# A change to a kernel

A Trainium2 kernel in raw Bass. Each change is traced through the code before it is run; then its result is given, and at the end why.

## The inputs

From the reference program:

~~~python
D_MODEL = 2048
BATCH = 1
SEQ = 256
DEPTH = 1
CHUNK = 64
N_META = 16
SSD_D_INNER = 2048
SSD_HEADDIM = 64
SSD_HEADS = SSD_D_INNER // SSD_HEADDIM
SSD_GROUPS = 8
SSD_STATE = 128
SSD_CONV = 4
SSD_XBC = SSD_D_INNER + 2 * SSD_GROUPS * SSD_STATE
CF_WIDTH = 2048
CF_CONV = 31
PEER_HEADS = 8
PEER_NKEYS = 128
PEER_EXPERTS = PEER_NKEYS * PEER_NKEYS
PEER_DKEY = 256
PEER_TOPK = 16
PEER_BLOCK = 128
OFF_Z = SSD_D_INNER
OFF_XBC = OFF_Z + SSD_XBC
OFF_DT = OFF_XBC + SSD_HEADS
OFF_CF = OFF_DT + 2 * CF_WIDTH
IN_COLS = OFF_CF + 2 * D_MODEL
LN_EPS = 1e-5
DN_ALPHA = (2.0 * DEPTH) ** 0.25
DN_BETA = (8.0 * DEPTH) ** -0.25
kernel_name = "hybrid_ssd_conformer_peer_block"
_drawn_inputs = setup_inputs
def setup_inputs(seed: int = 0) -> dict:
    key = jax.random.key(seed)
    ks = jax.random.split(key, 26)
    f32 = jnp.float32
    nrm = lambda k, shp, sc: jax.random.normal(k, shp, f32) * sc
    dt0 = jnp.exp(jax.random.uniform(ks[6], (DEPTH, SSD_HEADS), f32) * (math.log(0.1) - math.log(0.001)) + math.log(0.001))
    return {
        "x": nrm(ks[0], (BATCH, SEQ, D_MODEL), 1.0),
        "meta": nrm(ks[1], (N_META, D_MODEL), 1.0),
        "ln0_g": 1.0 + nrm(ks[2], (D_MODEL,), 0.02),
        "ln0_b": nrm(ks[3], (D_MODEL,), 0.02),
        "w_in": nrm(ks[4], (DEPTH, D_MODEL, IN_COLS), D_MODEL ** -0.5),
        "ssd_conv_w": nrm(ks[5], (DEPTH, SSD_CONV, SSD_XBC), SSD_CONV ** -0.5),
        "ssd_conv_b": nrm(ks[7], (DEPTH, SSD_XBC), 0.01),
        "ssd_dt_bias": dt0 + jnp.log(-jnp.expm1(-dt0)),
        "ssd_a_log": jnp.log(jax.random.uniform(ks[8], (DEPTH, SSD_HEADS), f32, 1.0, 16.0)),
        "ssd_d": 1.0 + nrm(ks[9], (DEPTH, SSD_HEADS), 0.1),
        "ssd_norm_w": 1.0 + nrm(ks[10], (DEPTH, SSD_D_INNER), 0.02),
        "ssd_out": nrm(ks[11], (DEPTH, SSD_D_INNER, D_MODEL), SSD_D_INNER ** -0.5),
        "cf_dw_w": nrm(ks[12], (DEPTH, CF_CONV, CF_WIDTH), CF_CONV ** -0.5),
        "cf_dw_b": nrm(ks[13], (DEPTH, CF_WIDTH), 0.01),
        "cf_ln_g": 1.0 + nrm(ks[14], (DEPTH, CF_WIDTH), 0.02),
        "cf_ln_b": nrm(ks[15], (DEPTH, CF_WIDTH), 0.02),
        "cf_out": nrm(ks[16], (DEPTH, CF_WIDTH, D_MODEL), CF_WIDTH ** -0.5),
        "w_o": nrm(ks[17], (DEPTH, D_MODEL, D_MODEL), DN_BETA * D_MODEL ** -0.5),
        "ln1_g": 1.0 + nrm(ks[18], (DEPTH, D_MODEL), 0.02),
        "ln1_b": nrm(ks[19], (DEPTH, D_MODEL), 0.02),
        "peer_wq": nrm(ks[20], (DEPTH, D_MODEL, PEER_HEADS * PEER_DKEY), D_MODEL ** -0.5),
        "peer_keys": nrm(ks[21], (DEPTH, 2, PEER_HEADS, PEER_NKEYS, PEER_DKEY // 2), (PEER_DKEY // 2) ** -0.5),
        "peer_u": nrm(ks[22], (DEPTH, PEER_EXPERTS, D_MODEL), D_MODEL ** -0.5),
        "peer_v": nrm(ks[23], (DEPTH, PEER_EXPERTS, D_MODEL), DN_BETA),
        "ln2_g": 1.0 + nrm(ks[24], (DEPTH, D_MODEL), 0.02),
        "ln2_b": nrm(ks[25], (DEPTH, D_MODEL), 0.02),
    }
def setup_inputs(seed=0):
    import zlib
    import numpy as np
    out = dict(_drawn_inputs(seed))
    spreads = {}
    factors = {'ssd_conv_b': 3.233,
     'ssd_norm_w': 2.884,
     'cf_dw_b': 3.59,
     'cf_ln_g': 3.374,
     'cf_ln_b': 3.373,
     'ln2_g': 2.84,
     'ln2_b': 2.73}
    for name, (base, spread) in spreads.items():
        noise = np.random.default_rng([zlib.crc32(name.encode()), seed]).standard_normal(out[name].shape)
        drawn = base * np.exp(spread * noise) if base else spread * noise
        out[name] = __import__('jax').numpy.asarray(drawn.astype(out[name].dtype))
    for name, factor in factors.items():
        out[name] = (out[name] * factor).astype(out[name].dtype)
    return out
~~~

## The kernel

This version passes the check below. Parts that the changes do not touch are left out, as marked.

~~~python
from contextlib import ExitStack
import concourse.bass as bass
from concourse import mybir
from concourse.alu_op_type import AluOpType as ALU
ACT = mybir.ActivationFunctionType
AX = mybir.AxisListType
F32 = mybir.dt.float32
U32 = mybir.dt.uint32
F32R = mybir.dt.float32r
P = 128
D = 2048
SEQ, META = 256, 16
L = META + SEQ
KT = D // P
SW = 256
NS = D // SW
GROUPS, HEADS, HPG, HD = 8, 32, 4, 64
KC, KF = 4, 31
# ... lines 19 to 27 left out
NT = SEQ // P
EPS = 1e-5
ALPHA = 2.0 ** 0.25
LOW = -3.0e38
UNITS = 4
KU = KT // UNITS
S_GROUP = 1
S_SSD = S_GROUP + 5 * GROUPS
S_CF = S_SSD + 2 * NS
S_WO = S_CF + 2 * NS
# ... lines 38 to 41 left out
LN_X, LN_META, LN_H1, LN_OUT = 0, 2, 3, 5
def build(nc, A, out):
    ds = bass.ds
# ... lines 45 to 47 left out
    with ExitStack() as ctx:
        def sb(name, shape, dt=F32):
            return ctx.enter_context(nc.sbuf_tensor(name, shape, dt))
# ... lines 51 to 54 left out
        def sem(name):
            return ctx.enter_context(nc.semaphore(name))
        mem_a, c_split = arena("mem_a", "c_split")
        mem_b, ym_split = arena("mem_b", "ym_split")
        h_split = sb("h_split", [P, 2, KT, L], F32R)
        rows = sb("rows", [P, NT, D])
        gain = sb("gain", [P, 2, D])
# ... lines 62 to 69 left out
        rinv = sb("rinv", [P, 2, SEQ])
        ident = sb("ident", [P, P])
# ... lines 72 to 77 left out
        pcol = sb("pcol", [P, 96])
        convw = sb("convw", [P, KC, 32])
        cfw = sb("cfw", [P, 4 * 124])
        dcol = sb("dcol", [P, KT])
        head = sb("head", [HEADS, 4])
        cs = sb("cs", [HEADS, L])
# ... lines 84 to 89 stand in the diff
        def f32(ap):
            return ap.bitcast(F32)
        scr = mem_a[:, 0:12 * L].rearrange("p (a b) -> p a b", b=L)
        xin, acc, xg = scr[:, 0:4, :], scr[:, 4:8, :], scr[:, 8:12, :]
        hsm = [scr[0:HEADS, i, :] for i in range(12)]
        vraw = mem_a[:, 3264:3808].rearrange("p (a b) -> p a b", a=2)
        gsig = mem_a[:, 3808:4352].rearrange("p (a b) -> p a b", a=2)
# ... lines 97 to 100 left out
        meta_t = mem_a[0:META, 5888:5888 + D]
# ... lines 102 to 112 left out
        cT = gflat.rearrange("p (a b) -> p a b", a=KT)
        csq = mem_a[:, 0:KT * SEQ].rearrange("p (a b) -> p a b", a=KT)
        res = [v, v2]
# ... lines 116 to 140 left out
        ps = ctx.enter_context(nc.psum_tensor("ps", [P, 8, 512], F32))
        T0, T1, T2, T3 = (ps[:, 4 + i, :] for i in range(4))
        x_loaded = [sem(f"x_loaded{i}") for i in range(NT)]
        meta_loaded, gain_loaded, param_loaded, keys_loaded = (sem(n) for n in (
            "meta_loaded", "gain_loaded", "param_loaded", "keys_loaded"))
        raw_loaded = [sem(f"raw_loaded{i}") for i in range(UNITS)]
        c_cols_loaded = [sem(f"c_cols_loaded{i}") for i in range(UNITS)]
        hi_ready, lo_ready, unit_done = sem("hi_ready"), sem("lo_ready"), sem("unit_done")
        u_loaded = [sem(f"u_loaded{i}") for i in range(UB)]
        v_loaded = [sem(f"v_loaded{i}") for i in range(UB)]
        const_step, const_ready = sem("const_step"), sem("const_ready")
        vec_step, gated = sem("vec_step"), sem("gated")
        var_ready, sd_done, ln_done = sem("var_ready"), sem("sd_done"), sem("ln_done")
        turned, turned_hi, turned_lo = sem("turned"), sem("turned_hi"), sem("turned_lo")
        rel_ready, w_ready, tabs_ready = sem("rel_ready"), sem("w_ready"), sem("tabs_ready")
        x1_ready, ex_ready, alog_ready, ecl_ready = (sem(n) for n in ("x1_ready", "ex_ready", "alog_ready", "ecl_ready"))
        tabs_done, tabs_copied, proj_copied = sem("tabs_done"), sem("tabs_copied"), sem("proj_copied")
        r_ready, csb_done, seg_ready, ecs_ready, exp_ready = (sem(n) for n in (
            "r_ready", "csb_done", "seg_ready", "ecs_ready", "exp_ready"))
        conv_ready, xg_ready, xpose_done, score_done = (sem(n) for n in (
            "conv_ready", "xg_ready", "xpose_done", "score_done"))
        xtm_ready, btm_ready, mt_ready, state_done, s_ready = (sem(n) for n in (
# ... lines 163 to 168 stand in the diff
            "c_ready"))
        m_ready = sem("m_ready")
        res_ready, res_turned, res_copied = sem("res_ready"), sem("res_turned"), sem("res_copied")
        q_copied, sc_done, sc_copied, topk_done = (sem(n) for n in ("q_copied", "sc_done", "sc_copied", "topk_done"))
        gexp_in, topk_step, weight_step = sem("gexp_in"), sem("topk_step"), sem("weight_step")
        ix_staged, u_used, v_used, gelu_ready, wgt_ready, diag_ready = (sem(n) for n in (
            "ix_staged", "u_used", "v_used", "gelu_ready", "wgt_ready", "diag_ready"))
        stored, waited = sem("stored"), sem("waited")
        block = ctx.enter_context(nc.Block())
        TURN_X = 3
        TURN_META = TURN_X + 4 * NT
# ... lines 180 to 185 left out
        def slab_done(eng, s):
            eng.wait_ge(unit_done, s * UNITS + UNITS)
# ... lines 188 to 204 left out
        def _(sp):
# ... lines 206 to 259 left out
            sp.wait_ge(c_ready, 4)
            load_gain(A["ln1_g"][0], A["ln1_b"][0])
            slab_done(sp, S_WO - 1)
            sp.dma_start(keyrow, A["peer_keys"][0].rearrange("s h n k -> n (s h) k")).then_inc(keys_loaded, 16)
            with sp.Fori(0, NS) as i:
                load(i + S_WQ, wq, i * SW)
# ... lines 266 to 274 stand in the diff
            pool.memset(causal[:, :], 1.0).then_inc(const_step, 1)
            pool.memset(ones[:, :], 1.0).then_inc(const_ready, 1)
            pool.memset(avg[:, :], 1.0 / D).then_inc(const_ready, 1)
            pool.memset(zero[:, :], 0.0).then_inc(const_ready, 1)
# ... lines 279 to 286 left out
            def low_parts(s, mine=range(UNITS)):
                for q in mine:
                    pool.wait_ge(hi_ready, s * UNITS + (q + 1))
                    pool.tensor_tensor(wlo[q][:, :, :], raw[q][:, :, :], f32(whi[q][:, :, :]), ALU.subtract).then_inc(
# ... lines 291 to 313 left out
        def _(pe):
            def turn(i, sources, waits=()):
                for s, n in waits:
                    pe.wait_ge(s, n)
                if i >= 4:
                    pe.wait_ge(turned_hi, i - 3)
                    if i - 4 in WITH_LO:
                        pe.wait_ge(turned_lo, WITH_LO.index(i - 4) + 1)
                at = 0
                for src in sources:
                    n = src.shape[0]
                    last = pe.transpose(ps[0:src.shape[1], 4 + i % 4, at:at + n], src, ident[0:n, 0:n])
                    at += n
                last.then_inc(turned, 1)
            def unit(s, q, bank0, act, tiles=2):
                pe.wait_ge(lo_ready, s * UNITS + (q + 1))
                for u in range(tiles):
                    for kk in range(KU):
                        k = q * KU + kk
                        hi, lo = act(k)
                        o = ps[:, bank0 + u, 0:hi.shape[-1]]
                        w_hi = whi[q][:, kk, u * P:(u + 1) * P]
                        w_lo = wlo[q][:, kk, u * P:(u + 1) * P]
                        pe.matmul(o, w_hi, hi, start=(k == 0), stop=False)
                        pe.matmul(o, w_hi, lo, start=False, stop=False)
                        last = pe.matmul(o, w_lo, hi, start=False, stop=(k == KT - 1))
                last.then_inc(unit_done, 1)
            def product(s, bank0, act, tiles=2):
                for q in range(UNITS):
                    unit(s, q, bank0, act, tiles)
            def split(tensor, a, b):
                return lambda k: (tensor[:, 0, k, a:b], tensor[:, 1, k, a:b])
            h_all, h_seq = split(h_split, 0, L), split(h_split, META, L)
            turn(0, [prow], [(const_ready, 7), (param_loaded, 16 * 14)])
            turn(1, [convrow])
            turn(2, [cfrow[:, a, :] for a in range(4)])
# ... lines 350 to 360 stand in the diff
                a, b = CHUNKS[c]
# ... lines 362 to 374 stand in the diff
                          start=True, stop=True).then_inc(csb_done, 1)
                pe.wait_ge(proj_copied, g * 5 + 6)
                product(g * 5 + (S_GROUP + 2), 0, h_all)
                pe.wait_ge(xg_ready, g * 4 + 4)
                for c in range(2):
                    for u in range(2):
                        a, b = CHUNKS[1 + c]
                        pe.transpose(T2[:, (2 * c + u) * P:(2 * c + u + 1) * P], xg[:, u, a:b], ident[:, :])
                pe.transpose(T3[:, 0:P], xg[:, 2, META:META + P], ident[:, :])
                pe.transpose(T3[0:META, P:2 * P], xg[:, 2, 0:META], ident[:, :])
# ... lines 385 to 403 stand in the diff
                    for c in range(2):
                        for r in range(2):
                            hh = 2 * u + r
                            o = ps[HD * r:HD * r + HD, 5, (2 * u + c) * P:(2 * u + c + 1) * P]
# ... lines 408 to 411 left out
                pe.wait_ge(proj_copied, g * 5 + 9)
                product(g * 5 + (S_GROUP + 4), 2, h_all)
                pe.wait_ge(sq_ready, g + 1)
# ... lines 415 to 430 stand in the diff
            last.then_inc(mean_done, 1)
            mix_pair(2, 0, S_SSD, y_act)
            pe.wait_ge(csq_ready, 1)
            for k in range(KT):
                last = pe.matmul(T1[:, 0:SEQ], avg[:, :], csq[:, k, :], start=(k == 0), stop=(k == KT - 1))
# ... lines 436 to 467 stand in the diff
                pe.wait_ge(q_copied, h + 2)
                pe.wait_ge(sc_copied, h + 1)
                for t in range(NT):
# ... lines 471 to 477 left out
            pe.nop().then_inc(sc_done, 2)
# ... lines 479 to 510 left out
        def _(act):
# ... lines 512 to 516 left out
            def high_parts(s, units=range(UNITS), bc=None):
                for q in units:
                    act.wait_ge(raw_loaded[q], s * 16 + 16)
                    if bc is not None:
                        act.wait_ge(c_cols_loaded[q], bc * 16 + 16)
                    if not (isinstance(s, int) and s == 0):
                        act.wait_ge(unit_done, s * UNITS + (q + 1 - UNITS))
                    act.activation(whi[q][:, :, :], raw[q][:, :, :], ACT.Copy).then_inc(hi_ready, 1)
# ... lines 525 to 557 left out
            act.activation(tm[0:META, 5, :], T1[0:META, 5 * HEADS:6 * HEADS], ACT.Copy).then_inc(tabs_copied, 1)
            act.activation(edec[:, :], T1[:, 6 * HEADS:7 * HEADS], ACT.Copy).then_inc(tabs_copied, 1)
            with act.Fori(0, GROUPS) as g:
# ... lines 561 to 563 left out
                act.wait_ge(conv_ready, g * 4 + 4)
                act.activation(xin[:, 0:2, :], ps[:, 0:2, 0:L], ACT.Copy).then_inc(proj_copied, 1)
                high_parts(s + 2)
                slab_done(act, s + 1)
                act.activation(xin[:, 2:4, :], ps[:, 2:4, 0:L], ACT.Copy).then_inc(proj_copied, 1)
                high_parts(s + 3, (0, 1))
                for i, tile in enumerate((g * 2, g * 2 + 1, g + 16, g + 24)):
                    act.wait_ge(conv_ready, g * 4 + (i + 5))
                    act.activation(xg[:, i, :], acc[:, i, :], ACT.Silu, bias=pcol[:, ds(tile, 1)]).then_inc(xg_ready, 1)
                high_parts(s + 3, (2,))
                act.wait_ge(seg_ready, g + 1)
                act.activation(ecs[:, :, :, :].rearrange("p c h i -> p c (h i)"), ps[:, 4:6, :], ACT.Exp).then_inc(
                    ecs_ready, 1)
# ... lines 577 to 589 stand in the diff
                act.wait_ge(v_ready, g + 1)
# ... lines 591 to 596 stand in the diff
            def sig_pair(i, base, s0, middle=lambda: None):
                s = i * 2 + s0
                high_parts(s + 1)
                slab_done(act, s)
                act.wait_ge(mix_ready, i + (base + 1))
                act.activation(v[:, :, :], ps[:, 0:2, 0:SEQ], ACT.Sigmoid).then_inc(sg_ready, 1)
                high_parts(s + 2, (0, 1))
                middle()
                high_parts(s + 2, (2, 3))
            with act.Fori(0, 2) as i:
                sig_pair(i, 0, S_SSD)
            def square():
                act.wait_ge(cen_ready, 1)
                act.activation(csq, cT, ACT.Square).then_inc(csq_ready, 1)
            sig_pair(2, 0, S_SSD, square)
            def cf_sd():
                act.wait_ge(cvar_done, 1)
                act.activation(rinv[:, 0, :], T1[:, 0:SEQ], ACT.Sqrt, bias=eps[:, :]).then_inc(csd_ready, 1)
            sig_pair(3, 0, S_SSD, cf_sd)
            with act.Fori(4, NS) as i:
                def silu():
                    act.wait_ge(cn_ready, 1)
                    for r in range(4):
                        k = i * 4 + (r - 16)
                        c = cT[:, ds(k, 1), :]
                        act.activation(c, c, ACT.Silu, bias=pcol[:, ds(k + 80, 1)],
                                       scale=pcol[:, ds(k + 64, 1)]).then_inc(silu_ready, 1)
                sig_pair(i, 0, S_SSD, silu)
            with act.Fori(0, NS) as i:
# ... lines 626 to 637 stand in the diff
            for t in range(NT):
                ln_sd(LN_H1 + t)
            for t in range(NT):
# ... lines 641 to 644 left out
            def sc_copy(h, j):
                act.wait_ge(sc_done, h + 3)
                act.wait_ge(topk_done, h + 1)
                act.activation(scs[j], ps[:, 2 + j, :].rearrange("p (a b) -> p a b", a=4), ACT.Copy).then_inc(
                    sc_copied, 1)
            def q_copy(h, j):
                slab_done(act, h + S_WQ)
                act.wait_ge(sc_done, h + 1)
                act.activation(qts[j][:, :, :], ps[:, 0:2, 0:SEQ], ACT.Copy).then_inc(q_copied, 1)
# ... lines 654 to 659 left out
            def step(s, par, tile_u, tile_v, scores, finds):
# ... lines 661 to 674 left out
                for k in range(TOPK):
                    if not (isinstance(s, int) and (s - 1) * TOPK + k < 4):
                        act.wait_ge(v_used, s * TOPK + (k - 3 - TOPK))
                    act.activation(diag[k % 4], ident[:, :], ACT.Copy, scale=wgt[:, 1 - par, k:k + 1]).then_inc(
# ... lines 679 to 683 left out
                    if isinstance(s, int) and s == PH + 1 and k == 7:
                        ln_sd(LN_OUT)
            run_steps(act, step)
            ln_sd(LN_OUT + 1)
        @block.vector
# ... lines 689 to 694 stand in the diff
            count = [0]
            def done(ins):
                ins.then_inc(vec_step, 1)
# ... lines 698 to 729 stand in the diff
            dve.wait_ge(turned_hi, TURN_META + 1)
            dve.tensor_tensor(h_split[:, 1, :, 0:META], bank(TURN_META)[:, 0:KT * META].rearrange(
                "p (a b) -> p a b", a=KT), f32(h_split[:, 0, :, 0:META]), ALU.subtract).then_inc(turned_lo, 1)
# ... lines 733 to 738 left out
            dve.scalar_tensor_tensor(xa, xb, -1.0, xb, ALU.mult, ALU.max).then_inc(x1_ready, 1)
# ... lines 740 to 769 left out
            a, b = CHUNKS[1]
            dve.tensor_scalar(rel[:, a:b], cs[:, a:b], cs[:, b - 1:b], None, ALU.subtract).then_inc(rel_ready, 1)
            dve.wait_ge(w_ready, 1)
# ... lines 773 to 815 stand in the diff
                def heads(ap):
                    return ap.rearrange("p (h d) -> p h d", d=HD)
                for c in range(2):
                    dve.tensor_tensor(heads(xdt[:, c, :]), heads(T2[:, c * 2 * P:(c + 1) * 2 * P]), per_head(c), ALU.mult)
# ... lines 820 to 825 stand in the diff
                hold()
                dve.wait_ge(exp_ready, g + 1)
                for c in range(2):
# ... lines 829 to 842 left out
                dve.tensor_tensor(state[:, 1, :], state[:, 1, :], T3[:, HPG * HD:2 * HPG * HD], ALU.add).then_inc(
                    s_ready, 1)
                dve.wait_ge(y_done, g + 1)
                for u in range(2):
                    done(dve.scalar_tensor_tensor(v[:, u, :], xg[:, u, META:L], dcol[:, ds(g * 2 + u, 1)],
                                                  T1[:, u * SEQ:(u + 1) * SEQ], ALU.mult, ALU.add))
# ... lines 849 to 889 stand in the diff
                slab_done(dve, i * 2 + (S_SSD + 1))
                dve.tensor_tensor(mix1[:, ds(i * 2, 2), :], v[:, :, :], branch, ALU.mult).then_inc(mix_ready, 1)
            with dve.Fori(0, 2) as i:
                mix_first(i)
            dve.wait_ge(mean_done, 1)
            dve.tensor_tensor(cT, cT, T0[:, 0:SEQ].unsqueeze(1).to_broadcast([P, KT, SEQ]),
                              ALU.subtract).then_inc(cen_ready, 1)
# ... lines 897 to 901 left out
            dve.tensor_tensor(cT, cT, rinv[:, 1, :].unsqueeze(1).to_broadcast([P, KT, SEQ]),
                              ALU.mult).then_inc(cn_ready, 1)
            mix_first(3)
            start = count[0]
            with dve.Fori(4, NS) as i:
                mix_first(i)
                dve.wait_ge(silu_ready, i * 4 - 12)
                tiles = ds(i * 4 - 16, 4)
                done(dve.tensor_copy(c_split[:, 0, tiles, :], cT[:, tiles, :]))
                dve.wait_ge(vec_step, i + (start - 3))
                dve.tensor_tensor(c_split[:, 1, tiles, :], cT[:, tiles, :], f32(c_split[:, 0, tiles, :]),
                                  ALU.subtract).then_inc(c_ready, 1)
            count[0] = start + 4
            start = count[0]
            with dve.Fori(0, NS) as i:
                dve.wait_ge(sg_ready, i + (NS + 2))
                slab_done(dve, i * 2 + (S_CF + 1))
                dve.tensor_tensor(v2[:, :, :], v[:, :, :], branch, ALU.mult).then_inc(mix_ready, 1)
                dve.wait_ge(mix_ready, i + (NS + 2))
                done(dve.tensor_tensor(v2[:, :, :], v2[:, :, :], mix1[:, ds(i * 2, 2), :], ALU.add))
                dve.wait_ge(vec_step, i * 2 + (start + 1))
                done(dve.tensor_copy(ym_split[:, 0, ds(i * 2, 2), :], v2[:, :, :]))
                dve.wait_ge(vec_step, i * 2 + (start + 2))
                dve.tensor_tensor(ym_split[:, 1, ds(i * 2, 2), :], v2[:, :, :], f32(ym_split[:, 0, ds(i * 2, 2), :]),
# ... lines 926 to 947 stand in the diff
            def find_experts(h, j):
                local = [0]
                def done(ins):
                    ins.then_inc(topk_step, 1)
                    local[0] += 1
                def hold():
                    dve.wait_ge(topk_step, h * TOPK_STEPS + local[0])
                    settle(dve)
# ... lines 956 to 1031 left out
            def weights(s, par):
                dve.wait_ge(gelu_ready, s)
                e = gates[:, ds(s - 1, 1), :].rearrange("p a b -> p (a b)")
                dve.tensor_reduce(gsum[:, par:par + 1], e, AX.X, ALU.add).then_inc(weight_step, 1)
                dve.wait_ge(weight_step, s * 2 - 1)
                dve.reciprocal(grec[:, par:par + 1], gsum[:, par:par + 1]).then_inc(weight_step, 1)
# ... lines 1038 to 1040 left out
                dve.scalar_tensor_tensor(wgt[:, 1 - par, :], gel[:, 1 - par, :], grec[:, par:par + 1], e,
                                         ALU.mult, ALU.mult).then_inc(wgt_ready, 1)
            def finish(t):
                dve.wait_ge(v_used, (t + 1) * PH * TOPK)
                dve.wait_ge(gain_loaded, 96)
                done(dve.scalar_tensor_tensor(rows[:, t, :], rows[:, t, :], ALPHA,
# ... lines 1047 to 1052 stand in the diff
                    if k == 1 and tile_v is not None:
                        weights(s, par)
                    if k == 4 and finds:
                        find_experts(s + 1, 1 - par)
                    if k == 6 and isinstance(s, int) and s == PH + 1:
                        finish(0)
                    if k == 8 and tile_u is not None:
# ... lines 1060 to 1065 left out
                        dve.tensor_copy(ixv[:, par, :], idx[:, ds(s, 1), :].rearrange("p a b -> p (a b)")).then_inc(
                            ix_staged, 1)
                    if tile_u is not None:
                        b = k % UB
                        dve.wait_ge(u_loaded[b], s * (TOPK // UB * 16) + (k // UB + 1) * 16)
                        dve.tensor_tensor_reduce(ubuf[b], ubuf[b], rows[:, tile_u, :], 1.0, 0.0,
                                                 ALU.mult, ALU.add, dots[:, par, k:k + 1]).then_inc(u_used, 1)
# ... lines 1073 to 1091 left out
~~~

## The check

Each version is built for the chip and then run in the instruction-level simulator with its race detector on. The run must end, and the outputs must be finite and agree with the reference within bounds. A version can fail by a data race, a semaphore race, a deadlock, NaN or inf, wrong values, a read of memory that it has not written, or a refusal by the build. The simulator fills memory that was never written with NaN and refuses most reads of bytes that still belong to an earlier tile.

## Change 1, to the kernel above

~~~diff
--- before.py
+++ after.py
@@ -84,6 +84,7 @@
         tm = sb("tm", [P, 6, HEADS])
         edec = sb("edec", [P, HEADS])
         stats = sb("stats", [P, 4, 6])
+        hstats = [sb(f"hstats{t}", [P, 4, 6]) for t in range(NT)]
         mv = sb("mv", [P, 2])
         sd = sb("sd", [P, 2])
         route = sb("route", [P, 720])
@@ -163,6 +164,7 @@
             "xtm_ready", "btm_ready", "mt_ready", "state_done", "s_ready"))
         y_done, v_ready, sq_ready, nsum_done, nsd_ready, ynorm_ready = (sem(n) for n in (
             "y_done", "v_ready", "sq_ready", "nsum_done", "nsd_ready", "ynorm_ready"))
+        glu_ready = sem("glu_ready")
         sg_ready, mix_ready = sem("sg_ready"), sem("mix_ready")
         cf_ready, mean_done, cen_ready, csq_ready, cvar_done, csd_ready, cn_ready, silu_ready, c_ready = (sem(n) for n in (
             "cf_ready", "mean_done", "cen_ready", "csq_ready", "cvar_done", "csd_ready", "cn_ready", "silu_ready",
@@ -266,9 +268,11 @@
             sp.wait_ge(lo_ready, S_END * UNITS)
             load_gain(A["ln2_g"][0], A["ln2_b"][0], gain2)
             for t in range(NT):
-                sp.wait_ge(ln_done, LN_OUT + t + 1)
-                sp.dma_start(out[0, t * P:(t + 1) * P, :], rows[:, t, :]).then_inc(stored, 16)
-            sp.wait_ge(stored, 16 * NT)
+                for half in range(2):
+                    sp.wait_ge(ln_done, 4 * (LN_OUT + t) + 2 * half + 2)
+                    c = slice(half * D // 2, (half + 1) * D // 2)
+                    sp.dma_start(out[0, t * P:(t + 1) * P, c], rows[:, t, c]).then_inc(stored, 16)
+            sp.wait_ge(stored, 2 * 16 * NT)
         @block.gpsimd
         def _(pool):
             pool.memset(ident[:, :], 0.0).then_inc(const_step, 1)
@@ -350,11 +354,13 @@
             for t in range(NT):
                 for q in range(4):
                     turn(TURN_X + 4 * t + q, [rows[:, t, (4 * q + r) * P:(4 * q + r + 1) * P] for r in range(4)],
-                         [(ln_done, LN_X + t + 1)])
-            turn(TURN_META, [meta_t[:, k * P:(k + 1) * P] for k in range(KT)], [(ln_done, LN_META + 1)])
+                         [(ln_done, 4 * (LN_X + t) + q + 1)])
+            turn(TURN_META, [meta_t[:, k * P:(k + 1) * P] for k in range(KT)], [(ln_done, 4 * (LN_META + 1))])
             pe.wait_ge(turned_hi, TURN_META + 1)
             pe.wait_ge(turned_lo, 4 * NT + 1)
             product(0, 0, h_all, tiles=1)
+            pe.wait_ge(x1_ready, 1)
+            product(S_GROUP, 0, h_all)
             pe.wait_ge(tabs_ready, 1)
             dtv, ncs, wst = hsm[4], hsm[5], hsm[6]
             for n, (tab, c) in enumerate(((dtv, 1), (dtv, 2), (ncs, 1), (ncs, 2), (wst, 1), (wst, 0))):
@@ -362,13 +368,15 @@
                 pe.transpose(T1[0:b - a, n * HEADS:(n + 1) * HEADS], tab[:, a:b], ident[0:HEADS, 0:HEADS])
             pe.matmul(T1[:, 6 * HEADS:7 * HEADS], hsm[7][:, 0:P], ident[0:HEADS, 0:HEADS],
                       start=True, stop=True).then_inc(tabs_done, 1)
-            pe.wait_ge(tabs_copied, 2)
-            with pe.Fori(0, GROUPS) as g:
-                pe.wait_ge(proj_copied, g * 5 + 3)
-                product(g * 5 + S_GROUP, 0, h_all)
+            def group(g, first=False):
+                if not first:
+                    pe.wait_ge(proj_copied, g * 5 + 3)
+                    product(g * 5 + S_GROUP, 0, h_all)
                 pe.wait_ge(proj_copied, g * 5 + 5)
                 product(g * 5 + (S_GROUP + 1), 2, h_all)
                 pe.wait_ge(r_ready, g + 1)
+                if first:
+                    pe.wait_ge(tabs_copied, 2)
                 pe.matmul(T0, ones[0:HEADS, :], rmask[:, 0, :, :].rearrange("p a b -> p (a b)"),
                           start=True, stop=True)
                 pe.matmul(T1, ones[0:HEADS, :], rmask[:, 1, :, :].rearrange("p a b -> p (a b)"),
@@ -385,19 +393,22 @@
                 for u in range(2):
                     last = pe.transpose(T3[0:META, (2 + u) * P:(3 + u) * P], xg[:, u, 0:META], ident[:, :])
                 last.then_inc(xpose_done, 1)
+                pe.wait_ge(proj_copied, g * 5 + 7)
+                for q in range(2):
+                    unit(g * 5 + (S_GROUP + 3), q, 2, h_seq)
                 pe.wait_ge(seg_ready, g + 1)
                 pe.wait_ge(ecs_ready, g + 1)
                 for c in range(2):
                     a, b = CHUNKS[1 + c]
                     last = pe.matmul(T0[:, c * P:(c + 1) * P], xg[:, 2, a:b], xg[:, 3, a:b], start=True, stop=True)
                 last.then_inc(score_done, 1)
-                pe.wait_ge(proj_copied, g * 5 + 7)
-                product(g * 5 + (S_GROUP + 3), 2, h_seq)
                 pe.wait_ge(xtm_ready, g + 1)
                 pe.wait_ge(btm_ready, g * 2 + 2)
                 pe.matmul(T3[:, 0:HPG * HD], btm[0:META, 1, :], xw[0:META, 1, :], start=True, stop=True)
                 pe.matmul(T3[:, HPG * HD:2 * HPG * HD], btm[:, 0, :], xw[:, 0, :],
                           start=True, stop=True).then_inc(state_done, 1)
+                for q in range(2, UNITS):
+                    unit(g * 5 + (S_GROUP + 3), q, 2, h_seq)
                 pe.wait_ge(mt_ready, g + 1)
                 pe.wait_ge(s_ready, g + 1)
                 for u in range(2):
@@ -415,16 +426,20 @@
                 for u in range(2):
                     last = pe.matmul(T2[:, 0:SEQ], ones[:, :], v2[:, u, :], start=(u == 0), stop=(u == 1))
                 last.then_inc(nsum_done, 1)
-            def mix_pair(i, base, s0, act):
+            group(0, True)
+            with pe.Fori(1, GROUPS) as g:
+                group(g)
+            def mix_pair(i, base, s0, act, branch=()):
                 pe.wait_ge(sg_ready, i + (base + 1))
                 product(i * 2 + s0, 0, h_seq)
+                for ready, n in branch:
+                    pe.wait_ge(ready, n)
                 pe.wait_ge(mix_ready, i + (base + 1))
                 product(i * 2 + (s0 + 1), 2, act)
             y_act, c_act = split(ym_split, 0, SEQ), split(c_split, 0, SEQ)
             pe.wait_ge(proj_copied, 5 * GROUPS + 5)
-            pe.wait_ge(ynorm_ready, GROUPS)
-            with pe.Fori(0, 2) as i:
-                mix_pair(i, 0, S_SSD, y_act)
+            mix_pair(0, 0, S_SSD, y_act, [(ynorm_ready, GROUPS)])
+            mix_pair(1, 0, S_SSD, y_act)
             pe.wait_ge(cf_ready, GROUPS + 1)
             for k in range(KT):
                 last = pe.matmul(T0[:, 0:SEQ], avg[:, :], cT[:, k, :], start=(k == 0), stop=(k == KT - 1))
@@ -436,32 +451,40 @@
             last.then_inc(cvar_done, 1)
             with pe.Fori(3, NS) as i:
                 mix_pair(i, 0, S_SSD, y_act)
-            pe.wait_ge(c_ready, 4)
-            with pe.Fori(0, NS) as i:
+            mix_pair(0, NS, S_CF, c_act, [(c_ready, 4)])
+            with pe.Fori(1, NS) as i:
                 mix_pair(i, NS, S_CF, c_act)
             m_act = split(ym_split, 0, SEQ)
             pe.nop().then_inc(res_turned, 2)
-            pe.wait_ge(mix_ready, 2 * NS + 1)
-            pe.wait_ge(m_ready, NS)
-            with pe.Fori(0, NS // 2) as i:
+            pe.wait_ge(sg_ready, 2 * NS + 1)
+            def turn_res(n, j):
+                pe.wait_ge(res_ready, n + 3)
+                pe.wait_ge(res_copied, n + 1)
+                for t in range(NT):
+                    for u in range(2):
+                        last = pe.transpose(ps[:, 4 + j, t * SW + u * P:t * SW + (u + 1) * P],
+                                            res[j][:, u, t * P:(t + 1) * P], ident[:, :])
+                last.then_inc(res_turned, 1)
+            pe.wait_ge(m_ready, NS - 1)
+            for q in range(UNITS):
+                if q == UNITS - 1:
+                    pe.wait_ge(m_ready, NS)
+                unit(S_WO, q, 0, m_act)
+            product(S_WO + 1, 2, m_act)
+            turn_res(0, 0)
+            with pe.Fori(1, NS // 2) as i:
                 for j in range(2):
                     pe.wait_ge(res_ready, i * 2 + (j + 1))
                     product(i * 2 + (S_WO + j), 2 * j, m_act)
-                for j in range(2):
-                    pe.wait_ge(res_ready, i * 2 + (j + 3))
-                    pe.wait_ge(res_copied, i * 2 + (j + 1))
-                    for t in range(NT):
-                        for u in range(2):
-                            last = pe.transpose(ps[:, 4 + j, t * SW + u * P:t * SW + (u + 1) * P],
-                                                res[j][:, u, t * P:(t + 1) * P], ident[:, :])
-                    last.then_inc(res_turned, 1)
+                    turn_res(i * 2 + (j - 1), 1 - j)
+            turn_res(NS - 1, 1)
             pe.wait_ge(res_copied, NS + 2)
             for q in range(4):
                 turn(TURN_KEYS + q, [keyrow[:, 4 * q + r, :] for r in range(4)], [(keys_loaded, 16)])
             for t in range(NT):
                 for q in range(4):
                     turn(TURN_H1 + 4 * t + q, [rows[:, t, (4 * q + r) * P:(4 * q + r + 1) * P] for r in range(4)],
-                         [(ln_done, LN_H1 + t + 1)])
+                         [(ln_done, 4 * (LN_H1 + t) + q + 1)])
             pe.wait_ge(turned_hi, TURN_END)
             pe.wait_ge(turned_lo, len(WITH_LO))
             def head_scores(h, j):
@@ -577,13 +600,12 @@
                 act.activation(seg[:, :, :, :], seg[:, :, :, :], ACT.Exp).then_inc(exp_ready, 1)
                 high_parts(s + 3, (3,))
                 slab_done(act, s + 2)
-                act.wait_ge(cf_ready, g + 1)
+                act.wait_ge(glu_ready, g + 1)
                 act.activation(vraw[:, :, :], ps[:, 0:2, 0:L], ACT.Copy).then_inc(proj_copied, 1)
-                high_parts(s + 4, (0, 1))
                 act.wait_ge(xtm_ready, g + 1)
                 act.activation(btm[:, 0, :], T3[:, 0:P], ACT.Copy).then_inc(btm_ready, 1)
                 act.activation(btm[0:META, 1, :], T3[0:META, P:2 * P], ACT.Copy).then_inc(btm_ready, 1)
-                high_parts(s + 4, (2, 3))
+                high_parts(s + 4)
                 slab_done(act, s + 3)
                 act.activation(zs[:, :, :], ps[:, 2:4, 0:SEQ], ACT.Silu).then_inc(proj_copied, 1)
                 high_parts(s + 5, (0, 1))
@@ -591,6 +613,7 @@
                 act.activation(v2[:, :, :], v[:, :, :], ACT.Square).then_inc(sq_ready, 1)
                 high_parts(s + 5, (2, 3))
                 slab_done(act, s + 4)
+                act.wait_ge(cf_ready, g + 1)
                 act.activation(gsig[:, :, :], ps[:, 2:4, 0:L], ACT.Sigmoid).then_inc(proj_copied, 1)
                 act.wait_ge(nsum_done, g + 1)
                 act.activation(rinv[:, 0, :], T2[:, 0:SEQ], ACT.Sqrt, bias=eps[:, :], scale=1.0 / SW).then_inc(nsd_ready, 1)
@@ -626,12 +649,12 @@
                 sig_pair(i, NS, S_CF)
             with act.Fori(0, NS // 2) as i:
                 high_parts(i * 2 + (S_WO + 1))
-                high_parts(i * 2 + (S_WO + 2), (0, 1))
                 for j in range(2):
                     act.wait_ge(res_turned, i * 2 + (j + 3))
                     act.activation(rows[:, :, ds(i * 2 * SW + j * SW, SW)],
                                    ps[:, 4 + j, :].rearrange("p (t n) -> p t n", t=NT), ACT.Copy).then_inc(res_copied, 1)
-                    high_parts(i * 2 + (S_WO + 2), (2 + j,))
+                    if j == 0:
+                        high_parts(i * 2 + (S_WO + 2))
             for q in range(4):
                 i = TURN_KEYS + q
                 turned_copy(i, keysT[:, 4 * q:4 * q + 4, :], bank(i).rearrange("p (a b) -> p a b", a=4))
@@ -689,6 +712,7 @@
         def _(dve):
             dve.nop().then_inc(conv_ready, 4)
             dve.nop().then_inc(cf_ready, 1)
+            dve.nop().then_inc(glu_ready, 1)
             dve.nop().then_inc(mix_ready, 1)
             dve.nop().then_inc(res_ready, 2)
             dve.nop().then_inc(topk_done, 2)
@@ -698,32 +722,40 @@
                 count[0] += 1
             def then():
                 dve.wait_ge(vec_step, count[0])
-            def layer_norm(n, rows_, p=P, gain=gain):
-                for q in range(4):
+            def ln_stats(rows_, p=P, stats=stats, quarters=range(4)):
+                for q in quarters:
                     last = dve.bn_stats(stats[0:p, q, :], rows_[:, q * 512:(q + 1) * 512])
                 done(last)
+            def layer_norm(n, rows_, p=P, gain=gain, stats=stats):
                 then()
                 dve.bn_aggr(mv[0:p, :], stats[0:p, :, :].rearrange("p a b -> p (a b)")).then_inc(var_ready, 1)
                 dve.wait_ge(var_ready, n + 1)
                 dve.wait_ge(sd_done, n + 1)
                 done(dve.reciprocal(sd[0:p, 1:2], sd[0:p, 0:1]))
                 then()
-                done(dve.tensor_scalar(rows_, rows_, mv[0:p, 0:1], sd[0:p, 1:2], ALU.subtract, ALU.mult))
-                then()
-                done(dve.tensor_tensor(rows_, rows_, gain[0:p, 0, :], ALU.mult))
-                then()
-                dve.tensor_tensor(rows_, rows_, gain[0:p, 1, :], ALU.add).then_inc(ln_done, 1)
+                for half in range(2):
+                    parts = [slice(q * 512, (q + 1) * 512) for q in (2 * half, 2 * half + 1)]
+                    for c in parts:
+                        done(dve.scalar_tensor_tensor(rows_[:, c], rows_[:, c], mv[0:p, 0:1], gain[0:p, 0, c],
+                                                      ALU.subtract, ALU.mult))
+                    for i, c in enumerate(parts):
+                        dve.wait_ge(vec_step, count[0] - 1 + i)
+                        dve.scalar_tensor_tensor(rows_[:, c], rows_[:, c], sd[0:p, 1:2], gain[0:p, 1, c],
+                                                 ALU.mult, ALU.add).then_inc(ln_done, 1)
             def turned_low(i, q, a, b):
                 dve.wait_ge(turned_hi, i + 1)
                 dve.tensor_tensor(h_split[:, 1, 4 * q:4 * q + 4, a:b], bank(i).rearrange("p (a b) -> p a b", a=4),
                                   f32(h_split[:, 0, 4 * q:4 * q + 4, a:b]), ALU.subtract).then_inc(turned_lo, 1)
-            dve.wait_ge(gain_loaded, 32)
             for t in range(NT):
                 dve.wait_ge(x_loaded[t], 16)
+                ln_stats(rows[:, t, :])
+                if t == 0:
+                    dve.wait_ge(gain_loaded, 32)
                 layer_norm(LN_X + t, rows[:, t, :])
             for t in range(NT):
                 if t == 1:
                     dve.wait_ge(meta_loaded, 16)
+                    ln_stats(meta_t, META)
                     layer_norm(LN_META, meta_t, META)
                 for q in range(4):
                     turned_low(TURN_X + 4 * t + q, q, META + t * P, META + (t + 1) * P)
@@ -773,43 +805,87 @@
             done(dve.tensor_tensor(wst, wst, dtv, ALU.mult))
             dve.wait_ge(ecl_ready, 1)
             dve.tensor_scalar(ecl[:, 0:P], ones[0:HEADS, :], head[:, 2:3], None, ALU.mult).then_inc(tabs_ready, 1)
-            PER = 4 * (KC - 1) + 1 + 2 + 2 + 1 + 2 + 1 + 2 * (KF - 1) + 1
+            PER = 4 * (KC - 1) + 1 + 2 + 2 + 3 + 2 * (KF - 1) + 1
             start = count[0]
-            with dve.Fori(0, GROUPS) as g:
-                count[0] = start
-                turn_ = g * PER
-                def hold(back=0):
-                    dve.wait_ge(vec_step, turn_ + (count[0] - back))
+            turn_ = [0]
+            def hold(back=0):
+                dve.wait_ge(vec_step, turn_[0] + (count[0] - back))
+            def norm_glu(g):
+                dve.wait_ge(nsd_ready, g + 1)
+                done(dve.reciprocal(rinv[:, 1, :], rinv[:, 0, :]))
+                hold()
+                for u in range(2):
+                    last = dve.scalar_tensor_tensor(v[:, u, :], v[:, u, :], pcol[:, ds(g * 2 + (32 + u), 1)],
+                                                    rinv[:, 1, :], ALU.mult, ALU.mult)
+                done(last)
+                hold()
+                done(dve.tensor_copy(ym_split[:, 0, ds(g * 2, 2), :], v[:, :, :]))
+                hold()
+                dve.tensor_tensor(ym_split[:, 1, ds(g * 2, 2), :], v[:, :, :], f32(ym_split[:, 0, ds(g * 2, 2), :]),
+                                  ALU.subtract).then_inc(ynorm_ready, 1)
+                dve.wait_ge(proj_copied, g * 5 + 10)
+                dve.tensor_tensor(gsig[:, :, :], gsig[:, :, :], vraw[:, :, :], ALU.mult).then_inc(glu_ready, 1)
+            def taps(g, first, end):
+                for back in range(first, end):
+                    k = KF - 1 - back
+                    t0 = max(META, back)
+                    for u in range(2):
+                        w = cfw[:, ds(g * 2 + (k * KT + u), 1)]
+                        if back == 0:
+                            if u == 0:
+                                dve.wait_ge(glu_ready, g + 2)
+                            ct = cT[:, ds(g * 2 + u, 1), :].rearrange("p a b -> p (a b)")
+                            ins = dve.tensor_scalar(ct, gsig[:, u, META:L], w, pcol[:, ds(g * 2 + (48 + u), 1)],
+                                                    ALU.mult, ALU.add)
+                        else:
+                            hold(1)
+                            o = cT[:, ds(g * 2 + u, 1), t0 - META:SEQ].rearrange("p a b -> p (a b)")
+                            ins = dve.scalar_tensor_tensor(o, gsig[:, u, t0 - back:L - back], w, o, ALU.mult, ALU.add)
+                        if k or u == 0:
+                            done(ins)
+                        else:
+                            ins.then_inc(cf_ready, 1)
+            def short_conv(g, half):
+                tiles = (g * 2, g * 2 + 1, g + 16, g + 24)
+                for k in range(KC - 1, -1, -1):
+                    for i in (2 * half, 2 * half + 1):
+                        w = convw[:, k, ds(tiles[i], 1)]
+                        m = KC - 1 - k
+                        if k == KC - 1:
+                            if i % 2 == 0:
+                                dve.wait_ge(proj_copied, g * 5 + (6 + half))
+                            done(dve.tensor_scalar(acc[:, i, :], xin[:, i, :], w, None, ALU.mult))
+                        else:
+                            hold(1 if k else 1 - i % 2)
+                            ins = dve.scalar_tensor_tensor(acc[:, i, m:L], xin[:, i, 0:L - m], w, acc[:, i, m:L],
+                                                           ALU.mult, ALU.add)
+                            if k:
+                                done(ins)
+                            else:
+                                ins.then_inc(conv_ready, 1)
+            def group(g, first=False):
+                def last_taps(a, b):
+                    if not first:
+                        taps(g - 1, a, b)
+                if not first:
+                    norm_glu(g - 1)
                 for c in range(2):
                     a, b = CHUNKS[1 + c]
                     last = dve.tensor_tensor(rmask[:, c, :, :],
                                              ident[0:HEADS, ds(g * HPG, HPG)].unsqueeze(2).to_broadcast([HEADS, HPG, P]),
                                              cs[:, a:b].unsqueeze(1).to_broadcast([HEADS, HPG, P]), ALU.mult)
                 last.then_inc(r_ready, 1)
-                tiles = (g * 2, g * 2 + 1, g + 16, g + 24)
-                for half in range(2):
-                    for k in range(KC - 1, -1, -1):
-                        for i in (2 * half, 2 * half + 1):
-                            w = convw[:, k, ds(tiles[i], 1)]
-                            m = KC - 1 - k
-                            if k == KC - 1:
-                                if i % 2 == 0:
-                                    dve.wait_ge(proj_copied, g * 5 + (6 + half))
-                                done(dve.tensor_scalar(acc[:, i, :], xin[:, i, :], w, None, ALU.mult))
-                            else:
-                                hold(1 if k else 1 - i % 2)
-                                ins = dve.scalar_tensor_tensor(acc[:, i, m:L], xin[:, i, 0:L - m], w, acc[:, i, m:L],
-                                                               ALU.mult, ALU.add)
-                                if k:
-                                    done(ins)
-                                else:
-                                    ins.then_inc(conv_ready, 1)
+                last_taps(0, 5)
+                short_conv(g, 0)
+                last_taps(5, 13)
+                short_conv(g, 1)
                 dve.wait_ge(csb_done, g + 1)
                 for c in range(2):
                     for hh in range(HPG):
                         last = dve.tensor_scalar(seg[:, c, hh, :], ps[:, 4 + c, hh * P:(hh + 1) * P],
                                                  tm[:, 2 + c, ds(g * HPG + hh, 1)], 0.0, ALU.add, ALU.min)
                 last.then_inc(seg_ready, 1)
+                last_taps(13, 19)
                 dve.wait_ge(xpose_done, g + 1)
                 def per_head(table, p=P):
                     return tm[0:p, table, ds(g * HPG, HPG)].unsqueeze(2).to_broadcast([p, HPG, HD])
@@ -820,6 +896,7 @@
                 dve.tensor_tensor(heads(xw[:, 0, :]), heads(T2[:, 0:2 * P]), per_head(4), ALU.mult)
                 dve.tensor_tensor(heads(xw[0:META, 1, :]), heads(T3[0:META, 2 * P:4 * P]), per_head(5, META),
                                   ALU.mult).then_inc(xtm_ready, 1)
+                last_taps(19, 24)
                 dve.wait_ge(score_done, g + 1)
                 done(dve.tensor_tensor(scm[:, :, :], T0[:, 0:2 * P].rearrange("p (c i) -> p c i", c=2),
                                        causal[:, :].unsqueeze(1).to_broadcast([P, 2, P]), ALU.mult))
@@ -849,41 +926,18 @@
                 hold()
                 dve.wait_ge(proj_copied, g * 5 + 9)
                 dve.tensor_tensor(v[:, :, :], v[:, :, :], zs[:, :, :], ALU.mult).then_inc(v_ready, 1)
-                dve.wait_ge(nsd_ready, g + 1)
-                done(dve.reciprocal(rinv[:, 1, :], rinv[:, 0, :]))
-                hold()
-                for u in range(2):
-                    last = dve.scalar_tensor_tensor(v[:, u, :], v[:, u, :], pcol[:, ds(g * 2 + (32 + u), 1)],
-                                                    rinv[:, 1, :], ALU.mult, ALU.mult)
-                done(last)
-                hold()
-                done(dve.tensor_copy(ym_split[:, 0, ds(g * 2, 2), :], v[:, :, :]))
-                hold()
-                dve.tensor_tensor(ym_split[:, 1, ds(g * 2, 2), :], v[:, :, :], f32(ym_split[:, 0, ds(g * 2, 2), :]),
-                                  ALU.subtract).then_inc(ynorm_ready, 1)
-                dve.wait_ge(proj_copied, g * 5 + 10)
-                done(dve.tensor_tensor(gsig[:, :, :], gsig[:, :, :], vraw[:, :, :], ALU.mult))
-                hold()
-                for k in range(KF - 1, -1, -1):
-                    back = KF - 1 - k
-                    t0 = max(META, back)
-                    for u in range(2):
-                        w = cfw[:, ds(g * 2 + (k * KT + u), 1)]
-                        if back == 0:
-                            ct = cT[:, ds(g * 2 + u, 1), :].rearrange("p a b -> p (a b)")
-                            ins = dve.tensor_scalar(ct, gsig[:, u, META:L], w, pcol[:, ds(g * 2 + (48 + u), 1)],
-                                                    ALU.mult, ALU.add)
-                        else:
-                            hold(1)
-                            o = cT[:, ds(g * 2 + u, 1), t0 - META:SEQ].rearrange("p a b -> p (a b)")
-                            ins = dve.scalar_tensor_tensor(o, gsig[:, u, t0 - back:L - back], w, o, ALU.mult, ALU.add)
-                        if k or u == 0:
-                            done(ins)
-                        else:
-                            ins.then_inc(cf_ready, 1)
-                body_steps = count[0] - start
-            assert PER == body_steps, (PER, body_steps)
-            count[0] = start + GROUPS * PER
+                last_taps(24, KF)
+            group(0, True)
+            start = count[0]
+            with dve.Fori(1, GROUPS) as g:
+                count[0] = start
+                turn_[0] = g * PER - PER
+                group(g)
+                assert PER == count[0] - start, (PER, count[0] - start)
+            count[0] = start + (GROUPS - 1) * PER
+            turn_[0] = 0
+            norm_glu(GROUPS - 1)
+            taps(GROUPS - 1, 0, KF)
             branch = ps[:, 2:4, 0:SEQ]
             def mix_first(i):
                 dve.wait_ge(sg_ready, i + 2)
@@ -926,22 +980,26 @@
                                   ALU.subtract).then_inc(m_ready, 1)
                 dve.wait_ge(m_ready, i + 1)
             count[0] = start + 2 * NS
-            start = count[0]
-            with dve.Fori(0, NS // 2) as i:
-                for j in range(2):
-                    slab_done(dve, i * 2 + (S_WO + j))
-                    dve.wait_ge(res_turned, i * 2 + (j + 1))
-                    r = res[j]
-                    done(dve.scalar_tensor_tensor(r[:, :, :], f32(h_split[:, 0, ds(i * 4 + 2 * j, 2), META:L]), ALPHA,
-                                                  ps[:, 2 * j:2 * j + 2, 0:SEQ], ALU.mult, ALU.add))
-                    dve.wait_ge(vec_step, i * 2 + (start + j + 1))
-                    dve.scalar_tensor_tensor(r[:, :, :], f32(h_split[:, 1, ds(i * 4 + 2 * j, 2), META:L]), ALPHA,
-                                             r[:, :, :], ALU.mult, ALU.add).then_inc(res_ready, 1)
-            count[0] = start + NS
-            dve.wait_ge(res_copied, NS + 2)
+            def chunk_stats(n):
+                dve.wait_ge(res_copied, 2 * n + 4)
+                for t in range(NT):
+                    ln_stats(rows[:, t, :], stats=hstats[t], quarters=[n])
+            for n in range(NS):
+                slab_done(dve, n + S_WO)
+                dve.wait_ge(res_turned, n + 1)
+                r, bank0 = res[n % 2], 2 * (n % 2)
+                tiles = slice(2 * n, 2 * n + 2)
+                done(dve.scalar_tensor_tensor(r[:, :, :], f32(h_split[:, 0, tiles, META:L]), ALPHA,
+                                              ps[:, bank0:bank0 + 2, 0:SEQ], ALU.mult, ALU.add))
+                then()
+                dve.scalar_tensor_tensor(r[:, :, :], f32(h_split[:, 1, tiles, META:L]), ALPHA,
+                                         r[:, :, :], ALU.mult, ALU.add).then_inc(res_ready, 1)
+                if n % 2 and n > 1:
+                    chunk_stats(n // 2 - 1)
+            chunk_stats(NS // 2 - 1)
             dve.wait_ge(gain_loaded, 64)
             for t in range(NT):
-                layer_norm(LN_H1 + t, rows[:, t, :])
+                layer_norm(LN_H1 + t, rows[:, t, :], stats=hstats[t])
             for t in range(NT):
                 for q in range(4):
                     turned_low(TURN_H1 + 4 * t + q, q, t * P, (t + 1) * P)
@@ -1047,6 +1105,7 @@
                                               ps[:, 4 * (1 - t):4 * (1 - t) + 4, :].rearrange("p a b -> p (a b)"),
                                               ALU.mult, ALU.add))
                 then()
+                ln_stats(rows[:, t, :])
                 layer_norm(LN_OUT + t, rows[:, t, :], gain=gain2)
             def step(s, par, tile_u, tile_v, scores, finds):
                 for k in range(TOPK):
~~~

### Trace

1. The diff, hunk by hunk.
- Adds `hstats` (two [P,4,6] tiles) and the semaphore `glu_ready`.
- SP stores `out` in halves, on `ln_done` counts multiplied by 4.
- PE: LN turns wait per quarter; slab `S_GROUP` moves before the tables behind `x1_ready`; group 0 is peeled; slab 3 is split around the score and state matmuls.
- PE tail: `mix_pair(0, ...)` takes the `ynorm_ready` wait between its two products; slabs S_CF and S_WO are eased likewise; `turn_res` is skewed.
- ACT: `vraw` waits for `glu_ready`, `gsig` for `cf_ready`; `high_parts` calls are regrouped.
- DVE: `layer_norm` is fused, `norm_glu` and `taps` run one group late, `PER` changes, and the residual loop is unrolled with `chunk_stats`.

2. LayerNorm counts. Each call gives `ln_done` four increments. LN_X tile 0 ends at 4, tile 1 at 8, meta at 12, H1 at 16 and 20, OUT at 24 and 28. PE waits 4*(LN_X+t)+q+1, so 1 to 8; meta waits 12. SP waits 4*5+2 = 22 for the first half and 24 for the second. Is the second op of a quarter ordered behind its first? With two `done` calls, `count[0] - 1 + i` waits for the first, then the second. The arithmetic is (x-mean)*g*rstd+b. This agrees with the old form up to rounding.

3. Step counts. A full trip has conv 12, scm 1, the other steps 2+2, `norm_glu` 3, and taps 2*31-1 = 61, in total 81. `PER` = 12+1+2+2+3+60+1 = 81. The old extra step was the GLU product, which now increments `glu_ready`. At g=1 `turn_[0]` is 0, at g=4 it is 243, at g=7 it is 486; afterwards `count` is start+567. These agree.

4. Do interleaved taps break `hold(1)`? Back 5 of the taps follows conv steps, so all but the newest step are waited for, which covers both back-4 taps. In the final tap pair, u=0 is counted, and u=1 with `hold(1)` still covers back 29 of u=1. The conv final taps use `1 - i % 2`, which covers their own k=1 step. No gap here.

5. `vraw` and `gsig`. `glu_ready` starts at 1. ACT at g=1 waits for 2, given by `norm_glu(0)` at the start of DVE trip 1, so `vraw` is free. `gsig` at g=1 waits `cf_ready` 2, which is given by `taps(0, 24, 31)` at the end of that trip. `norm_glu(1)` needs `proj_copied` 15, given by ACT after that. At g=7 the sigmoid needs `cf_ready` 8, from taps of group 6. No cycle appears.

6. Slab 3. Units 0 and 1 write banks 2 and 3 after `proj_copied` g*5+7. Their high parts are issued by ACT before its `seg_ready` wait. `high_parts(s + 4)` needs all four slab 3 units; PE issues units 2 and 3 after `btm_ready`, which ACT gives before that call. Banks 4 and 5 keep `seg_ready` and `ecs_ready`. The chain runs forward.

7. Early `S_GROUP`. It overwrites bank 0 after `x1_ready`. The lines that read bank 0 before it are left out. ACT writes `xin`, which aliases `hsm`, only after its own table copies, which need `tabs_done`; the alias is ordered.

8. The tail after group 7. The removed block is `pe.wait_ge(ynorm_ready, GROUPS)` ahead of all S_SSD work. The new first pair is:
`pe.wait_ge(sg_ready, i + (base + 1))`, `product(i * 2 + s0, 0, h_seq)`, then `ynorm_ready`, then the second product.
The second product reads `ym_split`, and that read remains guarded. Did the old wait guard anything else?

9. Slab S_SSD itself reads `h_split` and writes banks 0 and 1, free by `proj_copied` 45. Its completion, however, releases ACT in `sig_pair(0, ...)`: `slab_done(act, s)`, then `act.wait_ge(mix_ready, 1)`, then `act.activation(v[:, :, :], ps[:, 0:2, 0:SEQ], ACT.Sigmoid)`. `mix_ready` 1 comes from the opening `dve.nop()`. So ACT writes `v` as soon as S_SSD is done.

10. Who still uses `v`? `norm_glu(7)` on DVE multiplies `v` by the norm weight and `rinv[:, 1, :]` in place, copies `v` to `ym_split[:, 0, ...]`, then subtracts to form the low part, incrementing `ynorm_ready` to 8. It starts after `nsd_ready` 8, and after DVE's `last_taps(24, KF)` for group 6, which are 14 taps.

11. Does another line order these? Between the group loop and `sig_pair` ACT's printed code has no further wait; its last ones are `cf_ready` and `nsum_done`. `cf_ready` 8 at g=7 is the end of group 6's taps, before `norm_glu(7)`. `high_parts(s + 1)` waits `raw_loaded` and `unit_done` only. PE's `proj_copied` 45 is ACT's own `gsig` copy and `sg_ready` 1 is an opening value; neither depends on `norm_glu(7)`. Units wait `lo_ready`, which comes from Pool subtracting after `hi_ready`; some Pool and load lines are left out, but the printed ones carry no DVE dependence ahead of this slab.

12. In the old order S_SSD could start only with `ynorm_ready` at 8, so `slab_done` covered the last use of `v`. That edge has gone. The Trainium skill's architecture overview says engines run in parallel and synchronize only through semaphores, so nothing makes ACT's write follow DVE's accesses. If the sigmoid lands early, `ym_split` tiles 14 and 15 receive sigmoid data. If DVE's multiply lands late, the gate in `v` is damaged.

13. Other eased waits. S_CF's first product writes banks 0 and 1 and its sigmoid waits `mix_ready` 9, after DVE has used `v` in `mix_first(7)`. S_WO units 0 to 2 read tiles 0 to 11, covered by `m_ready` 7 (tiles 0 to 13); unit 3 waits 8. Banks 0 and 1 are free by `sg_ready` 17, and banks 2 and 3 by `m_ready` 8. `v` becomes `res[0]` only after the last combination in DVE order.

14. Residual tail. `turn_res(0, 0)` needs `res_ready` 3 and `res_copied` 1; the latter's starting count is in left-out lines, but `chunk_stats(0)` at 4 and the last at NS+2 = 10 fit a start of 2. DVE at n=2 waits `res_turned` 3, given by turn 0. ACT copies in the order of n. `chunk_stats(0)` comes at n=3, after columns 0 to 511 are copied. This chain advances.

15. Forecast. The unordered pair is ACT's first S_SSD sigmoid into `v` against DVE's `norm_glu(7)` accesses of `v`. No deadlock or count error was found to come earlier, and wrong values would only be a consequence of this conflict. The race detector should report a data race on SBUF.

Verdict before the run: it fails with a data race (chance of passing: 6 in 100).

### Result

The version failed with a data race.

~~~text
RaceCondition: Single-core race (core 0)
WRITE(v) without proper synchronization with prior op READ(v) which is DVE instruction #886, but this WRITE is only synchronized with DVE instructions through #881.
Prior Instruction I-10411 : DVE TensorTensor wait:S[vec_step]>=628 out=[dt.float32r@ym_split_50_set+7680:[[8192, 128], [1, 512]]] in=[dt.float32@v_set:[[512, 128], [1, 512]], dt.float32@ym_split_50_set+3584:[[8192, 128], [1, 512]]] op=AluOpType.subtract  update:S[ynorm_ready]++1
Current Instruction I-7958 : ACT Activation wait:S[mix_ready]>=R[Activation_tmp_7955] out=[dt.float32@v_set:[[512, 128], [1, 512]]] in=[dt.float32@ps_set:[[4096, 128], [512, 2], [1, 256]], 0, 1, 0] func=ActivationFunctionType.Sigmoid  update:S[sg_ready]++1
~~~

## Trying a fix

Steps 9 to 12 found this: DVE #886, I-10411, is the subtract of norm_glu(7) reading v; ACT's sigmoid I-7958 waits only on mix_ready and is ordered only through #881. ACT must wait for ynorm_ready at GROUPS before writing v, keeping the first product early.

~~~diff
--- before.py
+++ after.py
@@ -623,4 +623,5 @@
                 slab_done(act, s)
                 act.wait_ge(mix_ready, i + (base + 1))
+                act.wait_ge(ynorm_ready, GROUPS)
                 act.activation(v[:, :, :], ps[:, 0:2, 0:SEQ], ACT.Sigmoid).then_inc(sg_ready, 1)
                 high_parts(s + 2, (0, 1))
~~~

The eighth ynorm_ready increment comes from the last read of v in norm_glu(7), so the sigmoid is ordered behind all its accesses. That increment needs nsd_ready 8 and earlier DVE work, not the sigmoid, so no cycle appears. Later passes find the count already at 8. The residual tail's counts agree when recounted; the remaining risk is a later conflict, or a dependence in left-out lines, that the first error hid. Chance of passing: 85 in 100.

The patched version passed the check.

The pass confirms the missing edge, in the simulator only; the patched version was not run on a chip. The added wait cures the fault and keeps the first S_SSD product early. It gives up only the overlap of the first sigmoid with `norm_glu(7)`. Inside `sig_pair` it is repeated in all 16 calls, though only the first needs it; one wait ahead of the first `act.Fori(0, 2)` loop would order it too.

## Why change 1 failed

The deciding rule, from the Trainium skill's architecture overview, is that engines run in parallel and synchronize only through semaphores. Before the change, PE's `ynorm_ready` wait stood ahead of slab S_SSD, and ACT inherited it through `slab_done` before its first sigmoid wrote `v`. A chip has no other guard here, so an early sigmoid would corrupt `ym_split` or `v`; not run.

The trace in hindsight. The forecast was right. Steps 8 to 12 decided it: the removed wait, the sigmoid released by an opening `mix_ready`, and the late `norm_glu(7)`.

The counts hold on recount: `PER` 81, `turn_` 243 and 486, `cf_ready` 8, 14 taps, `ln_done` 22 and 24.

Step 11 leaned on left-out load and Pool lines; the message settles that doubt, since ACT is ordered only through #881. Steps 7 and 14 also rested on left-out lines, the readers of bank 0 and the opening `res_copied`. The pass of the patched version found no fault there in the simulator.

To carry over. When a wait on one engine is moved past a product to start it early, list what that product's completion releases on other engines, and check that each access there, here the write of `v`, has an edge other than the moved wait from every earlier read or write that it conflicts with.
